# A change to a kernel

A Trainium2 kernel in Tile for eight cores. Each change is traced through the code before it is run; then its result is given, and at the end why.

## The inputs

From the reference program:

~~~python
D_MODEL = 1024
BATCH = 1
SEQ = 1024
DEPTH = 1
CHUNK = 64
D_MIX = D_MODEL
M_HEADS = 4
M_WIDTH = D_MIX // 2
M_HEAD_DIM = M_WIDTH // M_HEADS
CONV_K = 4
A_HEAD_DIM = 64
A_WIDTH = D_MIX - M_WIDTH
A_HEADS = A_WIDTH // A_HEAD_DIM
A_KV_HEADS = 2
A_GROUPS = A_HEADS // A_KV_HEADS
WINDOW = 128
W_CHUNKS = WINDOW // CHUNK
REL_BUCKETS = 32
REL_MAX_DIST = 128
N_GROUPS = 4
EXPERTS_PER_GROUP = 4
N_EXPERTS = N_GROUPS * EXPERTS_PER_GROUP
TOP_K_INNER = 2
D_EXPERT = 512
RMS_EPS = 1e-6
PROJ_SIZES = (M_WIDTH, M_WIDTH, M_WIDTH, M_WIDTH, M_HEADS, M_HEADS,
              A_WIDTH, A_KV_HEADS * A_HEAD_DIM, A_KV_HEADS * A_HEAD_DIM)
PROJ_WIDTH = sum(PROJ_SIZES)
F_GATE_OFFSET = 4 * M_WIDTH + M_HEADS
kernel_name = "hymba_mlstm_swa_sink_hier_moe"
_drawn_inputs = setup_float32
def setup_float32(seed: int = 0) -> dict:
    key = jax.random.key(0)
    ks = jax.random.split(key, 20)
    f32 = jnp.float32
    nrm = lambda k, shape, sc: jax.random.normal(k, shape, f32) * sc
    b_in = nrm(ks[2], (DEPTH, PROJ_WIDTH), 0.02)
    b_in = b_in.at[:, F_GATE_OFFSET:F_GATE_OFFSET + M_HEADS].add(jnp.linspace(3.0, 6.0, M_HEADS))
    return {
        "x": nrm(ks[0], (BATCH, SEQ, D_MODEL), 1.0),
        "norm_mix": 1.0 + nrm(ks[1], (DEPTH, D_MODEL), 0.02),
        "w_in": nrm(ks[3], (DEPTH, D_MODEL, PROJ_WIDTH), D_MODEL ** -0.5),
        "b_in": b_in,
        "conv_qk": nrm(ks[4], (DEPTH, CONV_K, 2 * M_WIDTH), CONV_K ** -0.5),
        "mlstm_norm": 1.0 + nrm(ks[5], (DEPTH, M_WIDTH), 0.02),
        "sinks": nrm(ks[6], (DEPTH, A_HEADS), 0.5),
        "rel_bias": nrm(ks[7], (REL_BUCKETS, A_HEADS), 0.5),
        "w_out": nrm(ks[8], (DEPTH, D_MIX, D_MODEL), D_MIX ** -0.5),
        "norm_ffn": 1.0 + nrm(ks[9], (DEPTH, D_MODEL), 0.02),
        "w_grp": nrm(ks[10], (DEPTH, D_MODEL, N_GROUPS), D_MODEL ** -0.5),
        "b_grp": nrm(ks[11], (DEPTH, N_GROUPS), 0.01),
        "w_er": nrm(ks[12], (DEPTH, D_MODEL, N_EXPERTS), D_MODEL ** -0.5),
        "b_er": nrm(ks[13], (DEPTH, N_EXPERTS), 0.01),
        "w_gate": nrm(ks[14], (DEPTH, N_EXPERTS, D_MODEL, D_EXPERT), D_MODEL ** -0.5),
        "w_up": nrm(ks[15], (DEPTH, N_EXPERTS, D_MODEL, D_EXPERT), D_MODEL ** -0.5),
        "w_down": nrm(ks[16], (DEPTH, N_EXPERTS, D_EXPERT, D_MODEL), D_EXPERT ** -0.5),
        "norm_final": 1.0 + nrm(ks[17], (D_MODEL,), 0.02),
    }
def setup_float32(seed=0):
    import zlib
    import numpy as np
    out = dict(_drawn_inputs(seed))
    spreads = {}
    factors = {'mlstm_norm': 3.302,
     'sinks': 8.0,
     'b_grp': 15.47,
     'b_er': 20.486,
     'norm_final': 8.258,
     'norm_ffn': 3.346}
    for name, (base, spread) in spreads.items():
        noise = np.random.default_rng([zlib.crc32(name.encode()), seed]).standard_normal(out[name].shape)
        drawn = base * np.exp(spread * noise) if base else spread * noise
        out[name] = __import__('jax').numpy.asarray(drawn.astype(out[name].dtype))
    for name, factor in factors.items():
        out[name] = (out[name] * factor).astype(out[name].dtype)
    return out
def setup_inputs():
    return {k: jnp.asarray(v).astype(jnp.bfloat16) for k, v in setup_float32(0).items()}
~~~

## The kernel

This version passes the check below. Parts that the changes do not touch are left out, as marked.

~~~python
import numpy as np
import ml_dtypes
import concourse.bass as bass
from concourse import mybir
from concourse.replica_groups import PhysicalAddress, get_dma_mask_from_physical, logical_to_physical_core_id
from concourse.kernels.custom_comms.mesh import tile_mesh_allgather_device, tile_mesh_alltoall_device
BF = mybir.dt.bfloat16
F32 = mybir.dt.float32
F16 = mybir.dt.float16
U32 = mybir.dt.uint32
AF = mybir.ActivationFunctionType
ALU = mybir.AluOpType
AX = mybir.AxisListType
G = [list(range(8))]
EIGHT = ("core_a", "core_b", "hbm")
NEG = -1.0e30
NW = 3
KAPPA = 0.25 * 128.0 ** -0.5
def input_shard_spec():
    return {
        "rel_bias": (None, ("core_a", "core_b")),
        "sinks": (None, ("core_a", "core_b")),
    }
def _buckets():
    def small(n):
        if n < 8:
            return n
        for lim, b in ((12, 8), (16, 9), (23, 10), (32, 11), (46, 12), (64, 13), (91, 14)):
            if n < lim:
                return b
        return 15
    return [small(abs(i - 191)) + (16 if i > 191 else 0) for i in range(320)]
def _consts():
    b = np.zeros((128, 352), np.float32)
    b[:, 0:128] = np.eye(128)
    b[:, 128:256] = (np.arange(128)[:, None] < np.arange(128)[None, :])
    b[:, 256:320] = np.arange(64)
    b[:, 320:336] = np.arange(16)
    b[:, 336:352] = np.arange(16) // 4
    oh = np.zeros((32, 320), np.float32)
    for i, k in enumerate(_buckets()):
        oh[k, i] = 1.0
    pt = np.zeros((8, 128, 2), np.float32)
    for p in range(8):
        pt[p, :, 0] = p % 2
        pt[p, :, 1] = 0.0 if p % 2 else NEG
    bf = ml_dtypes.bfloat16
    return b.astype(bf), oh.astype(bf), pt
def kernel(tc, ins, outs):
    nc = tc.nc
    V, S, T, PL, SY = nc.vector, nc.scalar, nc.tensor, nc.gpsimd, nc.sync
    cb_np, oh_np, pt_np = _consts()
    cb_d = nc.inline_tensor(cb_np, name="cb")
    oh_d = nc.inline_tensor(oh_np, name="oh")
    pt_d = nc.inline_tensor(pt_np, name="ptab")
    bias_d = nc.dram_tensor("bias_scr", [128, 2, 320], F32)
    pid = nc.partition_id()
    half = pid % 2
    head = pid // 2
    kvh = pid // 4
    x_d = ins["x"][0]
    with tc.sbuf_pool(name="sb", bufs=1) as sb, tc.psum_pool(name="ps", bufs=8) as pp, \
            tc.sbuf_pool(name="wk", bufs=2) as wk:
        from contextlib import ExitStack
        es_a = ExitStack()
        es_b = ExitStack()
        PERS = {"iou", "rbf", "onesq", "cbs", "rows", "cfs", "xown", "nffb", "nfin", "wo", "wg0", "wg1", "wu0", "wu1", "wd0", "wd1", "onesf",
                "onesb", "epst", "cols", "rb", "wr", "wrf", "mra", "mrm"}
        es_1 = ExitStack()
        P1 = {"xa0", "xa1", "xa2", "xa3", "xh", "wqk", "wtl", "dg", "Rb", "bbc", "ball"} | {f"xh{k}" for k in range(8)} | {f"xl{k}" for k in range(8)}
        cur = [es_a.enter_context(tc.sbuf_pool(name="pa", bufs=1))]
        pa1 = es_1.enter_context(tc.sbuf_pool(name="pa1", bufs=1))
        def mk(name, shape, dt=F32):
            return (sb if name in PERS else pa1 if name in P1 else cur[0]).tile(shape, dt, name=name, tag=name)
        def ps(shape=(128, 512), dt=F32):
            return pp.tile(list(shape), dt, name="psb", tag="psb")
        S.preload_act_table_set("natural_log_exp_and_others")
        cb = mk("cbs", [128, 352], BF)
        SY.dma_start(out=cb[:], in_=cb_d[:, :])
        identb, ut = cb[:, 0:128], cb[:, 128:256]
        xt_ = []
        for j in range(4):
            t = mk(f"xa{j}", [128, 1024], BF)
            SY.dma_start(out=t[:], in_=x_d[bass.ds(half * 512 + 128 * j, 128), :])
            xt_.append(t)
        xh = mk("xh", [128, 1024], BF)
        SY.dma_start(out=xh[:], in_=x_d[bass.ds(half * 384, 128), :])
        xs = [xh] + xt_
        rows = mk("rows", [32, 128], BF)
        SY.dma_start(out=rows[0:8, :], in_=ins["norm_mix"][0].rearrange("(a b) -> a b", b=128))
        SY.dma_start(out=rows[8:16, :], in_=ins["norm_ffn"][0].rearrange("(a b) -> a b", b=128))
        SY.dma_start(out=rows[16:20, :], in_=ins["mlstm_norm"][0].rearrange("(a b) -> a b", b=128))
        SY.dma_start(out=rows[20:22, :], in_=ins["b_in"][0, 0:1024].rearrange("(a b) -> a b", b=512)[:, bass.ds(head * 128, 128)])
        SY.dma_start(out=rows[22:26, :], in_=ins["conv_qk"][0, :, bass.ds(head * 128, 128)])
        SY.dma_start(out=rows[26:30, :], in_=ins["conv_qk"][0, :, bass.ds(head * 128 + 512, 128)])
        ball = mk("ball", [1, 2824], BF)
        SY.dma_start(out=ball[:], in_=ins["b_in"][:, :])
        oh = mk("ohs", [32, 320], BF)
        SY.dma_start(out=oh[:], in_=oh_d[:, :])
        relb = mk("relb", [32, 2], BF)
        SY.dma_start(out=relb[:], in_=ins["rel_bias"][:, :])
        w_d = ins["w_in"][0].rearrange("(k p) c -> p k c", p=128)
        wqk = mk("wqk", [128, 8, 256], BF)
        wtl = mk("wtl", [128, 8, 520], BF)
        SY.dma_start(out=wtl[:, :, 0:128], in_=w_d[:, :, bass.ds(head * 128 + 1024, 128)])
        SY.dma_start(out=wtl[:, :, 128:136], in_=w_d[:, :, 2048:2056])
        SY.dma_start(out=wqk[:, :, 128:256], in_=w_d[:, :, bass.ds(head * 128 + 512, 128)])
        SY.dma_start(out=wqk[:, :, 0:128], in_=w_d[:, :, bass.ds(head * 128, 128)])
        SY.dma_start(out=wtl[:, :, 136:264], in_=w_d[:, :, bass.ds(head * 128 + 2056, 128)])
        SY.dma_start(out=wtl[:, :, 264:328], in_=w_d[:, :, bass.ds(kvh * 64 + 2568, 64)])
        SY.dma_start(out=wtl[:, :, 328:392], in_=w_d[:, :, bass.ds(kvh * 64 + 2696, 64)])
        SY.dma_start(out=wtl[:, :, 392:520], in_=w_d[:, :, bass.ds(head * 128 + 1536, 128)])
        flag = mk("flag", [128, 2], F32)
        SY.dma_start(out=flag[:], in_=pt_d[bass.ds(pid, 1), :, :].rearrange("a p c -> (a p) c"))
        sink = mk("sink", [128, 2], BF)
        SY.dma_start(out=sink[:], in_=ins["sinks"][:, :].to_broadcast([128, 2]))
        xown = mk("xown", [128, 1024], BF)
        wr = mk("wr", [128, 8, 20], BF)
        rb = mk("rb", [128, 20], BF)
        nffb = mk("nffb", [128, 1024], BF)
        nfin = mk("nfin", [128, 1024], BF)
        es_m = ExitStack()
        es_m.enter_context(tc.manual_schedule(engines={mybir.EngineType.SP, mybir.EngineType.PE, mybir.EngineType.Activation, mybir.EngineType.DVE}))
        onesf = mk("onesf", [128, 128], F32)
        V.memset(onesf[:], 1.0)
        onesq = mk("onesq", [128, 128], BF)
        PL.memset(onesq[:], 1.0)
        onesb = mk("onesb", [1, 128], BF)
        V.memset(onesb[:], 1.0)
# ... lines 130 to 133 left out
        fum = mk("fum", [65, 512], F32)
        PL.memset(fum[:], 0.0)
        sel3 = mk("sel3", [65, 3], F32)
        PL.memset(sel3[:], 0.0)
        for n in range(3):
            PL.memset(sel3[32 * n:32 * n + 1, n:n + 1], 1.0)
        one5 = mk("one512", [1, 512], F32)
        PL.memset(one5[:], 1.0)
        cf = mk("cfs", [128, 224], F32)
        PL.tensor_copy(cf[:, 0:128], cb[:, 0:128])
        PL.tensor_copy(cf[:, 128:224], cb[:, 256:352])
        identf, iota64, iota16, grp16 = cf[:, 0:128], cf[:, 128:192], cf[:, 192:208], cf[:, 208:224]
        iou = mk("iou", [128, 32], U32)
        PL.tensor_copy(iou[:], cb[:, 320:352])
        wrf = mk("wrf", [128, 8, 24], F32)
        PL.memset(wrf[:], 0.0)
        rbf = mk("rbf", [128, 24], F32)
        PL.memset(rbf[:], -3.0e38)
        id16 = mk("id16", [128, 128], F16)
        PL.tensor_copy(id16[:], cb[:, 0:128])
        ss = mk("ss", [128, 5], F32)
        for t in (1, 2, 3, 4, 0):
            j = wk.tile([128, 1024], BF, name="junk")
            if t in (2, 4):
                V.scalar_tensor_tensor(j[:], xs[t][:], 1.0, xs[t][:], ALU.mult, ALU.mult, accum_out=ss[:, t:t + 1])
            else:
                S.activation(j[:], xs[t][:], AF.Square, accum_out=ss[:, t:t + 1])
        rstd = mk("rstd", [128, 5], F32)
        S.activation(rstd[:], ss[:], AF.Ln, bias=eps, scale=1.0 / 1024)
        S.activation(rstd[:], rstd[:], AF.Exp, scale=-0.5)
        cps = ps([128, 32], BF)
        T.transpose(cps[:, 0:30], rows[0:30, :], identb[0:30, 0:30])
        cols = mk("cols", [128, 32], F32)
        V.tensor_copy(cols[:, 0:30], cps[:, 0:30])
# ... lines 168 to 171 left out
        for o, n, src in bofs:
            V.tensor_copy(brow[:, o:o + n], ball[:, src:src + n] if isinstance(src, int) else ball[:, bass.ds(src, n)])
        xh_, xl_ = [], []
        tps = {}
        def xtrans(k):
            p = ps([128, 640], BF)
            for t in range(5):
                T.transpose(p[:, t * 128:(t + 1) * 128], xs[t][:, k * 128:(k + 1) * 128], identb)
            tps[k] = p
        wmp = ps()
        for _ in range(24):
            T.matmul(wmp[:, 0:128], identb, identb, start=True, stop=True)
        xtrans(0)
        xtrans(1)
        dg = mk("dg", [128, 5, 128], F32)
        V.tensor_tensor(dg[:], identf.rearrange("p (a c) -> p a c", a=1).to_broadcast([128, 5, 128]),
                        rstd[:].rearrange("p (a c) -> p a c", c=1).to_broadcast([128, 5, 128]), ALU.mult)
        Rb = mk("Rb", [128, 640], F32)
        pr = [ps(), ps()]
        T.matmul(pr[0][:, 0:384], onesf[:], dg[:, 0:3, :].rearrange("p a c -> p (a c)"), start=True, stop=True)
        T.matmul(pr[1][:, 0:256], onesf[:], dg[:, 3:5, :].rearrange("p a c -> p (a c)"), start=True, stop=True)
        S.copy(Rb[:, 0:384], pr[0][:, 0:384])
# ... lines 194 to 201 left out
        BW = SY.dma_start(out=bias_d[:, :, :], in_=bsk[:])
# ... lines 203 to 207 left out
        SY.dma_start(out=bias[:], in_=bass.AP(bias_d, 127, [[639, 128], [320, 2], [1, 192]]))
        SY.dma_start(out=xown[:], in_=x_d.rearrange("(a s) d -> s a d", s=8)[bass.ds(pid, 1), :, :].rearrange("s a d -> (s a) d"))
        SY.dma_start(out=rb[:, 0:4], in_=ins["b_grp"][:, :].to_broadcast([128, 4]))
        SY.dma_start(out=rb[:, 4:20], in_=ins["b_er"][:, :].to_broadcast([128, 16]))
        SY.dma_start(out=wr[:, :, 0:4], in_=ins["w_grp"][0].rearrange("(k p) c -> p k c", p=128))
        SY.dma_start(out=wr[:, :, 4:20], in_=ins["w_er"][0].rearrange("(k p) c -> p k c", p=128))
        SY.dma_start(out=nffb[:], in_=ins["norm_ffn"][:, :].to_broadcast([128, 1024]))
        wg, wu, wd = [], [], []
        def load_expert(e, after=None):
            for nm, lst, shp, src in (("wg", wg, [128, 8, 512], "w_gate"), ("wu", wu, [128, 8, 512], "w_up"), ("wd", wd, [128, 4, 1024], "w_down")):
                t = mk(f"{nm}{e}", shp, BF)
                d = SY.dma_start(out=t[:], in_=ins[src][0, bass.ds(pid * 2 + e, 1)].rearrange("a (k p) f -> p (a k) f", p=128))
                if after is not None:
                    tc.add_manual_dep(d.ins, after.ins.name, mybir.DependencyInfo(mybir.DependencyClass.Sync, mybir.DependencyReason.DATA), reason="late weights")
                lst.append(t)
            return d
# ... lines 224 to 234 left out
        pv = [ps([128, 2, 136]), ps([128, 2, 136])]
        def mm1(k):
            hl = (xh_[k], xl_[k])
            for t in range(4):
                for i in range(2):
                    if k == 0 and i == 0 and t % 2 == 0:
                        T.matmul(pv[t // 2][:], onesb[:], brow[:, 0:136].rearrange("p (a c) -> p a c", a=1).to_broadcast([1, 2, 136]), start=True, stop=False)
                    T.matmul(pv[t // 2][:, t % 2, :], hl[i][:, 128 + t * 128:256 + t * 128], wtl[:, k, 0:136], start=False, stop=(k == 7 and i == 1 and t % 2 == 1))
            for c in (1, 0):
                w = wqk[:, k, c * 128:(c + 1) * 128]
                for i in range(2):
                    T.matmul(pqk[c][:], w, hl[i][:, 128:640], start=(k == 0 and i == 0), stop=(k == 7 and i == 1))
        tmps = {}
        def lo_part(k):
            (PL if k % 2 else V).tensor_sub(xl_[k][:], tmps[k][:], xh_[k][:])
        for k in range(8):
            tmps[k] = wk.tile([128, 640], F32, name="xtmp", bufs=3)
# ... lines 252 to 287 left out
        V.tensor_scalar(pre[0][:, 0:3], pre[0][:, 0:3], flag[:, 0:1], None, ALU.mult)
        def cw(c, j):
            return cols[:, 22 + 4 * c + j:23 + 4 * c + j]
        def conv(c):
            for j in range(1, 4):
                V.scalar_tensor_tensor(cvs[c][:], pre[c][:, j:j + 512], cw(c, j), cvs[c][:], ALU.mult, ALU.add)
# ... lines 294 to 299 left out
        za = [mk(f"za{t}", [128, 2, 256], F16) for t in range(3)]
        def zt(t):
            return za[2][:, 0, :] if t == 0 else za[(t - 1) // 2][:, (t - 1) % 2, :]
        def att_proj(ts):
            p = ps([128, 2, 256])
            c0 = 264 if ts[0] == 0 else 136
            n = len(ts)
            T.matmul(p[:, 0:n, 0:392 - c0], onesb[:], brow[:, c0:392].rearrange("p (a c) -> p a c", a=1).to_broadcast([1, n, 392 - c0]), start=True, stop=False)
            for m, t in enumerate(ts):
                for k in range(8):
                    T.matmul(p[:, m, 0:392 - c0], xh_[k][:, t * 128:(t + 1) * 128], wtl[:, k, c0:392], start=False, stop=(k == 7 and m == n - 1))
            return p
# ... lines 312 to 337 left out
        for t in range(4):
            T.transpose(pk[:, t * 128:(t + 1) * 128], kT[:, t * 128:(t + 1) * 128], identf)
        def conv_step(c, j):
            V.scalar_tensor_tensor(cvs[c][:], pre[c][:, j:j + 512], cw(c, j), cvs[c][:], ALU.mult, ALU.add)
        conv_step(0, 1)
# ... lines 343 to 352 left out
        pq = pp.tile([64, 2, 512], F16, name="psq", tag="psb")
# ... lines 354 to 358 left out
        pkk = pp.tile([64, 640], F16, name="pskk", tag="psb")
# ... lines 360 to 364 left out
        T.matmul(po_[:], onesb[:], brow[:, 392:520].rearrange("p (a c) -> p a c", a=1).to_broadcast([1, 4, 128]), start=True, stop=False)
        def o_proj(t):
            sl = slice(128 + t * 128, 256 + t * 128)
            for k in range(8):
                for i in range(2):
                    T.matmul(po_[:, t, :], (xh_[k], xl_[k])[i][:, sl], wtl[:, k, 392:520], start=False, stop=(k == 7 and i == 1 and t == 3))
# ... lines 371 to 378 left out
        PT = mk("PTa", [128, 8, 256], F16)
        psc = {}
        def score_mm(i):
            psc[i] = ps([128, 2, 192])
            for h in range(2):
                T.matmul(psc[i][:, h, :], aqT[:, h, i * 128:(i + 1) * 128], akT[:, 64 + 128 * i:256 + 128 * i], start=True, stop=True)
        def score_add(i):
            V.scalar_tensor_tensor(sc[:, 2 * i:2 * i + 2, :], psc[i][:], 0.125, (bias0 if i == 0 else bias)[:], ALU.mult, ALU.add)
        def row_max(b):
            r = slice(4 * b, 4 * b + 4)
            mxb = mx[:, 2 * b:2 * b + 2, :].rearrange("p a b -> p (a b)")
            V.tensor_reduce(mxb, sc[:, r, :], AX.X, ALU.max)
            V.tensor_max(mxb, mxb, sinkf[:, 2 * b:2 * b + 2, :].rearrange("p a b -> p (a b)"))
            V.tensor_scalar(nmx[:, r], mxb, -1.0, None, ALU.mult)
            V.tensor_add(es[:, r], sinkf[:, 2 * b:2 * b + 2, :].rearrange("p a b -> p (a b)"), nmx[:, r])
        def soft_exp(b):
            for g in range(4 * b, 4 * b + 4):
                S.activation(Pm[:, g, 64:256], sc[:, g, :], AF.Exp, bias=nmx[:, g:g + 1], accum_out=sm[:, g:g + 1])
# ... lines 397 to 423 left out
        D = []
# ... lines 425 to 431 left out
        to = cvs[1][:].rearrange("p (a c) -> p a c", a=4)
# ... lines 433 to 436 left out
        es_1.close()
        cur[0] = es_a.enter_context(tc.sbuf_pool(name="pa2", bufs=1, reuse_waits="tile"))
        PL.tensor_tensor(wrf[:, :, 0:4], wr[:, :, 0:4], nf_c.rearrange("p (a c) -> p a c", c=1).to_broadcast([128, 8, 4]), ALU.mult)
        PL.tensor_tensor(wrf[:, :, 8:24], wr[:, :, 4:20], nf_c.rearrange("p (a c) -> p a c", c=1).to_broadcast([128, 8, 16]), ALU.mult)
        PL.tensor_copy(rbf[:, 0:4], rb[:, 0:4])
        PL.tensor_copy(rbf[:, 8:24], rb[:, 4:20])
        def w_mm(b):
            w = 512 - 128 * b
            p = ps()
            T.matmul(p[:, 0:w], kT[:, b * 128:(b + 1) * 128], qT[:, b * 128:512], start=True, stop=True)
            t = mk(f"W{b}", [128, w], F32)
            V.tensor_mul(t[:], p[:, 0:w], D[b][:])
            Wt.append(t)
        def pt_mm(i):
            p = pp.tile([128, 2, 256], F16, name="pspt", tag="psb")
            for h in range(2):
                for u in range(2):
                    T.transpose(p[:, h, u * 128:(u + 1) * 128], Pm[:, 2 * i + h, u * 128:(u + 1) * 128], id16[:])
            (S.copy if i % 2 else V.tensor_copy)(PT[:, 2 * i:2 * i + 2, :], p[:])
# ... lines 456 to 462 left out
        pn = [ps(), ps()]
        def intra(j):
            o = pn[j // 2][:, (j % 2) * 129:(j % 2) * 129 + 129]
            for b in range(j + 1):
                T.matmul(o, Wt[b][:, (j - b) * 128:(j - b + 1) * 128], vaug[:, b, :], start=(b == 0), stop=(b == j))
# ... lines 468 to 506 left out
        for j in range(4):
            jk = wk.tile([128, 128], F32, name="jk")
# ... lines 509 to 523 left out
        load_expert(1, mixw)
        SY.dma_start(out=nfin[:], in_=ins["norm_final"].rearrange("(a d) -> a d", a=1).to_broadcast([128, 1024]))
        mrm = mk("mrm", [64, 8, 128], F32)
        tile_mesh_alltoall_device(tc, mrm[:], mixm[:], "R (q S) i f -> S (i q) R f", replica_groups=G, stream="mixm")
        es_a.close()
        cur[0] = es_b.enter_context(tc.sbuf_pool(name="pb", bufs=1, reuse_waits="tile"))
        wk2 = es_b.enter_context(tc.sbuf_pool(name="wk2", bufs=2, reuse_waits="tile"))
        po2 = [ps(), ps()]
        for hf in range(2):
            T.matmul(po2[hf][:], identb, xown[:, hf * 512:(hf + 1) * 512], start=True, stop=False)
        for part, mr in ((1, mra), (0, mrm)):
            mTh = mk(f"mTh{part}", [128, 4, 128], BF)
            mTl = mk(f"mTl{part}", [128, 4, 128], BF)
            p = ps([128, 4, 128])
            for h in range(4):
                for hf in range(2):
                    T.transpose(p[:, h, hf * 64:(hf + 1) * 64], mr[:, 2 * h + hf, :], identf[0:64, 0:64])
            if part == 0:
                tm = mk("tm", [128, 4, 128], F32)
                V.tensor_tensor(tm[:], p[:], ml_c.rearrange("p (a o) -> p a o", o=1).to_broadcast([128, 4, 128]), ALU.mult)
                S.copy(mTh[:], tm[:])
                V.tensor_sub(mTl[:], tm[:], mTh[:])
            else:
                S.copy(mTh[:], p[:])
                V.tensor_sub(mTl[:], p[:], mTh[:])
            for i, mt in enumerate((mTh, mTl)):
                for k in range(4):
                    for hf in range(2):
                        T.matmul(po2[hf][:], mt[:, k, :], wo[:, 4 * part + k, hf * 512:(hf + 1) * 512], start=False, stop=(part == 0 and k == 3 and i == 1))
        x1 = mk("x1", [128, 1024], F32)
        V.tensor_copy(x1[:, 0:512], po2[0][:])
        S.copy(x1[:, 512:1024], po2[1][:])
        hw = mk("hw", [128, 1024], F32)
        PL.tensor_mul(hw[:, 0:512], x1[:, 0:512], nffb[:, 0:512])
        PL.tensor_mul(hw[:, 512:1024], x1[:, 512:1024], nffb[:, 512:1024])
        xnT = mk("xnT", [128, 8, 128], F32)
        for hb in range(2):
            p = ps([128, 4, 128])
            for k in range(4):
                T.transpose(p[:, k, :], x1[:, (4 * hb + k) * 128:(4 * hb + k + 1) * 128], identf)
            (S.copy if hb else V.tensor_copy)(xnT[:, 4 * hb:4 * hb + 4, :], p[:])
        s2 = mk("s2", [128, 4], F32)
        j = wk2.tile([128, 1024], F32, name="junkf", bufs=1)
        S.activation(j[:], x1[:], AF.Square, accum_out=s2[:, 0:1])
        S.activation(s2[:, 1:2], s2[:, 0:1], AF.Ln, bias=eps, scale=1.0 / 1024)
        S.activation(s2[:, 1:2], s2[:, 1:2], AF.Exp, scale=-0.5)
# ... lines 570 to 573 left out
        lg = mk("lg", [128, 24], F32)
        V.scalar_tensor_tensor(lg[:], p[:, 0:24], r2, rbf[:], ALU.mult, ALU.add)
        hn2 = mk("hn2", [128, 1024], BF)
        S.activation(hn2[:], hw[:], AF.Copy, scale=r2)
# ... lines 578 to 582 left out
        V.tensor_tensor(sel[:], iou[:, 16:32], gidx[:, 0:1].to_broadcast([128, 16]), ALU.not_equal)
        V.scalar_tensor_tensor(sel[:], sel[:], -3.0e38, lg[:, 8:24], ALU.mult, ALU.add)
        e8 = mk("e8", [128, 8], F32)
        eidx = mk("eidx", [128, 8], U32)
        V.max(e8[:], sel[:])
        V.max_index(eidx[:], e8[:], sel[:])
        A = mk("A", [128, 2, 16], F32)
# ... lines 590 to 593 left out
        p = ps()
        T.matmul(p[:, 0:16], ut, Ab[:], start=True, stop=True)
        rk = mk("rk", [128, 16], F32)
        V.scalar_tensor_tensor(rk[:], p[:, 0:16], 1.0, Ab[:], ALU.add, ALU.mult)
        NS = 16 * NW
        rke = rk[:].rearrange("p (s e o) -> p e s o", e=2, o=1)
        Pk = [mk(f"Pk{e}", [128, 8, NS], BF) for e in range(2)]
        for e in range(2):
            V.tensor_tensor(Pk[e][:], rke[:, e].to_broadcast([128, 8, NS]),
                            iota64[:, 1:NS + 1].rearrange("p (o c) -> p o c", o=1).to_broadcast([128, 8, NS]), ALU.is_equal)
        pg = mk("pg", [128, 4], F32)
        V.tensor_scalar(pg[:, 3:4], g8[:, 0:1], -1.0, None, ALU.mult)
        ge = mk("ge", [128, 4], F32)
        S.activation(ge[:], lg[:, 0:4], AF.Exp, bias=pg[:, 3:4], accum_out=pg[:, 0:1])
        w2 = mk("w2", [128, 4], F32)
        V.tensor_sub(w2[:, 0:1], e8[:, 1:2], e8[:, 0:1])
        S.activation(w2[:, 1:2], w2[:, 0:1], AF.Exp)
        pn = ps()
        T.matmul(pn[:, 0:16], onesq[:], Ab[:], start=True, stop=True)
        cnt = mk("cnt", [16, 16], F32)
        S.copy(cnt[:], pn[0:16, 0:16])
        cntr = mk("cntr", [16, 8, 2], F32)
        tile_mesh_alltoall_device(tc, cntr[:], cnt[:].rearrange("p (s e) -> p s e", e=2), replica_groups=G, stream="cnt")
        rcv = []
        for e in range(2):
            snd = mk(f"snd{e}", [128, 8, 8, NS], BF)
            for k in range(8):
                p = ps([128, 8, NS])
                T.matmul(p[:], hn2[:, k * 128:(k + 1) * 128], Pk[e][:], start=True, stop=True)
                (S.copy if k % 2 else V.tensor_copy)(snd[:, :, k, :], p[:])
            r = mk(f"rcv{e}", [128, 8, 8, NS], BF)
            tile_mesh_alltoall_device(tc, r[:].rearrange("p r k c -> p r (k c)"), snd[:].rearrange("p r k c -> p r (k c)"), replica_groups=G, stream=f"x{e}")
            rcv.append(r)
        Pg = mk("Pg", [128, 2, NW, 8, 16], BF)
        V.tensor_scalar(w2[:, 2:3], w2[:, 1:2], 1.0, None, ALU.add)
        V.tensor_mul(w2[:, 2:3], w2[:, 2:3], pg[:, 0:1])
        V.reciprocal(w2[:, 2:3], w2[:, 2:3])
        V.tensor_mul(w2[:, 3:4], w2[:, 2:3], w2[:, 1:2])
        gw = mk("gw", [128, 16], F32)
        V.tensor_scalar(gw[:], A[:, 0, :], w2[:, 2:3], None, ALU.mult)
        V.scalar_tensor_tensor(gw[:], A[:, 1, :], w2[:, 3:4], gw[:], ALU.mult, ALU.add)
        gwe = gw[:].rearrange("p (s e o) -> p e s o", e=2, o=1)
        for e in range(2):
            for w in range(NW):
                V.tensor_tensor(Pg[:, e, w], Pk[e][:, :, w * 16:(w + 1) * 16], gwe[:, e].to_broadcast([128, 8, 16]), ALU.mult)
        PTm = mk("PTm", [128, 2 * NW, 128], BF)
        for g in range(2 * NW):
            p = ps([128, 128], BF)
            T.transpose(p[:], Pg[:, g // NW, g % NW].rearrange("p s c -> p (s c)"), identb)
            (S.copy if g % 2 else V.tensor_copy)(PTm[:, g, :], p[:])
        cmx = mk("cmx", [16, 2], F32)
        V.tensor_reduce(cmx[:], cntr[:].rearrange("p r e -> p e r"), AX.X, ALU.max)
        cmi = mk("cmi", [16, 4], U32)
        V.tensor_copy(cmi[:, 0:2], cmx[:])
        V.tensor_reduce(cmx[0:1, 0:1], cnt[0:1, :], AX.X, ALU.max)
        V.tensor_copy(cmi[0:1, 2:3], cmx[0:1, 0:1])
        ENG3 = (mybir.EngineType.PE, mybir.EngineType.Activation, mybir.EngineType.DVE)
        need = [nc.values_load(cmi[0:1, e:e + 1], engines=ENG3, min_val=0, max_val=128) for e in range(2)]
        ysb = [mk(f"ysb{e}", [128, NW, 1024], BF) for e in range(2)]
        yrc = [mk(f"yrc{e}", [128, NW, 1024], BF) for e in range(2)]
        for e in range(2):
            PL.memset(ysb[e][:, 2:NW, :], 0.0)
        def ffn(e, w0, nw):
            n = nw * 128
            hT = wk2.tile([128, 4, nw, 8, 16], BF, name=f"hT{nw}")
            for f in range(4):
                pgt, pup = ps([128, 8, nw * 16]), ps([128, 8, nw * 16])
                for pt, wt in ((pgt, wg[e]), (pup, wu[e])):
                    for k in range(8):
                        T.matmul(pt[:], wt[:, k, f * 128:(f + 1) * 128], rcv[e][:, :, k, w0 * 16:(w0 + nw) * 16], start=(k == 0), stop=(k == 7))
                sg = wk2.tile([128, 8, nw * 16], F32, name=f"sg{nw}")
                S.activation(sg[:], pgt[:], AF.Silu)
                V.tensor_mul(hT[:, f].rearrange("p w r c -> p r w c"), sg[:].rearrange("p r (w c) -> p r w c", c=16),
                             pup[:].rearrange("p r (w c) -> p r w c", c=16))
            pd = [[ps() for hf in range(2)] for w in range(nw)]
            for f in range(4):
                for w in range(nw):
                    for hf in range(2):
                        T.matmul(pd[w][hf][:], hT[:, f, w].rearrange("p r c -> p (r c)"), wd[e][:, f, hf * 512:(hf + 1) * 512], start=(f == 0), stop=(f == 3))
            for w in range(nw):
                for hf in range(2):
                    (S.copy if hf else V.tensor_copy)(ysb[e][:, w0 + w, hf * 512:(hf + 1) * 512], pd[w][hf][:])
        po3 = [ps(), ps()]
        def combine(e):
            for w in range(NW):
                for hf in range(2):
                    T.matmul(po3[hf][:], PTm[:, e * NW + w, :], yrc[e][:, w, hf * 512:(hf + 1) * 512], start=(e == 0 and w == 0), stop=(e == 1 and w == NW - 1))
        for e in range(2):
            ffn(e, 0, 2)
            for w in range(2, NW):
                with tc.If(need[e] > 16 * w):
                    ffn(e, w, 1)
            tile_mesh_alltoall_device(tc, yrc[e][:], ysb[e][:], "R (S c) g f -> S (R c) g f", replica_groups=G, stream=f"y{e}")
        H = (slice(0, 512), slice(512, 1024))
        over = nc.values_load(cmi[0:1, 2:3], engines=ENG3 + (mybir.EngineType.SP,), min_val=0, max_val=128)
        with tc.If(over > NS):
            gov = mk("gov", [128, 16], F32)
            V.tensor_scalar(gov[:], rk[:], float(NS) + 0.5, None, ALU.is_ge)
            V.tensor_mul(gov[:], gov[:], gw[:])
            hn2T = cur[0].tile([128, 8, 128], BF, name="hn2T", tag="snd1")
            for k in range(8):
                p = ps([128, 128], BF)
                T.transpose(p[:], hn2[:, k * 128:(k + 1) * 128], identb)
                V.tensor_copy(hn2T[:, k, :], p[:])
            cni = mk("cni", [1, 16], U32)
            V.tensor_copy(cni[:], cnt[0:1, :])
            for ex in range(16):
              mine = nc.values_load(cni[0:1, ex:ex + 1], engines=ENG3 + (mybir.EngineType.SP,), min_val=0, max_val=128)
              with tc.If(mine > NS):
                SY.dma_start(out=wg[0][:], in_=ins["w_gate"][0, ex].rearrange("(k p) f -> p k f", p=128))
                SY.dma_start(out=wu[0][:], in_=ins["w_up"][0, ex].rearrange("(k p) f -> p k f", p=128))
                SY.dma_start(out=wd[0][:], in_=ins["w_down"][0, ex].rearrange("(k p) f -> p k f", p=128))
                hO = wk2.tile([128, 4, 128], BF, name="hO")
                for f in range(4):
                    pgt, pup = ps(), ps()
                    for pt, wt in ((pgt, wg[0]), (pup, wu[0])):
                        for k in range(8):
                            T.matmul(pt[:, 0:128], wt[:, k, f * 128:(f + 1) * 128], hn2T[:, k, :], start=(k == 0), stop=(k == 7))
                    sg = wk2.tile([128, 8, 16], F32, name="sg1")
                    sgf = sg[:].rearrange("p r c -> p (r c)")
                    S.activation(sgf, pgt[:, 0:128], AF.Silu)
                    V.tensor_mul(hO[:, f, :], sgf, pup[:, 0:128])
                for hf in range(2):
                    p = ps()
                    for f in range(4):
                        T.matmul(p[:], hO[:, f, :], wd[0][:, f, H[hf]], start=(f == 0), stop=(f == 3))
                    V.scalar_tensor_tensor(x1[:, H[hf]], p[:], gov[:, ex:ex + 1], x1[:, H[hf]], ALU.mult, ALU.add)
        S.preload_act_table_set("natural_log_exp_and_others")
        combine(0)
        combine(1)
        x2 = mk("x2", [128, 1024], F32)
        for hf in range(2):
            V.tensor_add(x2[:, H[hf]], po3[hf][:], x1[:, H[hf]])
        s3 = mk("s3", [128, 4], F32)
        xf = cur[0].tile([128, 1024], F32, name="xf", tag="snd0")
        for hf in range(2):
            j = wk2.tile([128, 512], F32, name="jf", bufs=1)
            S.activation(j[:], x2[:, H[hf]], AF.Square, accum_out=s3[:, hf:hf + 1])
            V.tensor_mul(xf[:, H[hf]], x2[:, H[hf]], nfin[:, H[hf]])
        V.tensor_add(s3[:, 2:3], s3[:, 0:1], s3[:, 1:2])
        S.activation(s3[:, 3:4], s3[:, 2:3], AF.Ln, bias=eps, scale=1.0 / 1024)
        S.activation(s3[:, 3:4], s3[:, 3:4], AF.Exp, scale=-0.5)
        ob = mk("ob", [128, 1024], BF)
        S.activation(ob[:, H[0]], xf[:, H[0]], AF.Copy, scale=s3[:, 3:4])
        V.tensor_scalar(ob[:, H[1]], xf[:, H[1]], s3[:, 3:4], None, ALU.mult)
        oa = [cur[0].tile([128, n, 1024], BF, name=f"oall{g}", tag=f"oall{g}") for g, n in enumerate((3, 4))]
        with tc.collective(replica_groups=G, shared_outs=[oa[0][:], oa[1][:]], sems=2, stream="out") as cc:
            for arm in tc.SwitchCoreId([mybir.EngineType.Pool], n=256):
                me = int(arm.logical)
                base = me - me % 8
                root = logical_to_physical_core_id(base, arm.node_id_4)
                dst = PhysicalAddress.from_phys(root, node_id=arm.node_id_4)
                def mask(r):
                    return get_dma_mask_from_physical(logical_to_physical_core_id(base + r, arm.node_id_4), root)
                r = me - base
                if r:
                    g = 0 if r < 4 else 1
                    cc.remote_dma(oa[g][:, r - 1 - 3 * g, :], ob[:], remote_sem=cc.sems[g], pid=dst.pnc, routing_id=dst.rid, dma_engine_mask=mask(r))
                else:
                    cc.wait_entry_barrier(synchronizes=[])
                    for g, rr in enumerate((range(1, 4), range(4, 8))):
                        cc.wait_inc(cc.sems[g], sum(bin(mask(r)).count("1") for r in rr), acquire=[oa[g][:]])
        with tc.If(pid == 0):
            out_v = outs[0][0].rearrange("(a r) d -> a r d", r=8)
            SY.dma_start(out=out_v[:, 0:1, :], in_=ob[:].rearrange("p (a d) -> p a d", a=1))
            SY.dma_start(out=out_v[:, 1:4, :], in_=oa[0][:])
            SY.dma_start(out=out_v[:, 4:8, :], in_=oa[1][:])
        es_m.close()
        es_b.close()
~~~

## The check

Each version is built for the chip and then run in the instruction-level simulator with its race detector on. The run must end, and the outputs must be finite and agree with the reference within bounds. A version can fail by a data race, a semaphore race, a deadlock, NaN or inf, wrong values, a read of memory that it has not written, or a refusal by the build. The simulator fills memory that was never written with NaN and refuses most reads of bytes that still belong to an earlier tile. Tile gives a tile its slot at its first write; tiles of one tag take their slots in the order in which the code first writes them, while other ready work may be reordered; a deadlock over slots is found when the kernel is built.

## Change 1, to the kernel above

~~~diff
--- before.py
+++ after.py
@@ -59,9 +59,11 @@
     head = pid // 2
     kvh = pid // 4
     x_d = ins["x"][0]
-    with tc.sbuf_pool(name="sb", bufs=1) as sb, tc.psum_pool(name="ps", bufs=8) as pp, \
-            tc.sbuf_pool(name="wk", bufs=2) as wk:
+    with tc.sbuf_pool(name="sb", bufs=1) as sb, tc.sbuf_pool(name="wk", bufs=2) as wk:
         from contextlib import ExitStack
+        es_p = ExitStack()
+        pp = es_p.enter_context(tc.psum_pool(name="ps", bufs=8))
+        psp = [pp]
         es_a = ExitStack()
         es_b = ExitStack()
         PERS = {"iou", "rbf", "onesq", "cbs", "rows", "cfs", "xown", "nffb", "nfin", "wo", "wg0", "wg1", "wu0", "wu1", "wd0", "wd1", "onesf",
@@ -73,7 +75,7 @@
         def mk(name, shape, dt=F32):
             return (sb if name in PERS else pa1 if name in P1 else cur[0]).tile(shape, dt, name=name, tag=name)
         def ps(shape=(128, 512), dt=F32):
-            return pp.tile(list(shape), dt, name="psb", tag="psb")
+            return psp[0].tile(list(shape), dt, name="psb", tag="psb")
         S.preload_act_table_set("natural_log_exp_and_others")
         cb = mk("cbs", [128, 352], BF)
         SY.dma_start(out=cb[:], in_=cb_d[:, :])
@@ -636,11 +638,6 @@
         for e in range(2):
             for w in range(NW):
                 V.tensor_tensor(Pg[:, e, w], Pk[e][:, :, w * 16:(w + 1) * 16], gwe[:, e].to_broadcast([128, 8, 16]), ALU.mult)
-        PTm = mk("PTm", [128, 2 * NW, 128], BF)
-        for g in range(2 * NW):
-            p = ps([128, 128], BF)
-            T.transpose(p[:], Pg[:, g // NW, g % NW].rearrange("p s c -> p (s c)"), identb)
-            (S.copy if g % 2 else V.tensor_copy)(PTm[:, g, :], p[:])
         cmx = mk("cmx", [16, 2], F32)
         V.tensor_reduce(cmx[:], cntr[:].rearrange("p r e -> p e r"), AX.X, ALU.max)
         cmi = mk("cmi", [16, 4], U32)
@@ -648,11 +645,14 @@
         V.tensor_reduce(cmx[0:1, 0:1], cnt[0:1, :], AX.X, ALU.max)
         V.tensor_copy(cmi[0:1, 2:3], cmx[0:1, 0:1])
         ENG3 = (mybir.EngineType.PE, mybir.EngineType.Activation, mybir.EngineType.DVE)
-        need = [nc.values_load(cmi[0:1, e:e + 1], engines=ENG3, min_val=0, max_val=128) for e in range(2)]
-        ysb = [mk(f"ysb{e}", [128, NW, 1024], BF) for e in range(2)]
-        yrc = [mk(f"yrc{e}", [128, NW, 1024], BF) for e in range(2)]
-        for e in range(2):
-            PL.memset(ysb[e][:, 2:NW, :], 0.0)
+        H = (slice(0, 512), slice(512, 1024))
+        YN = ((NW,), (2, NW - 2))
+        ysb = [[mk(f"ysb{e}{a}", [128, n, 1024], BF) for a, n in enumerate(YN[e])] for e in range(2)]
+        yrc = [[mk(f"yrc{e}{a}", [128, n, 1024], BF) for a, n in enumerate(YN[e])] for e in range(2)]
+        PL.memset(ysb[0][0][:, 2:NW, :], 0.0)
+        PL.memset(ysb[1][1][:], 0.0)
+        def yslot(y, e, w):
+            return y[0][0][:, w, :] if e == 0 else y[1][w // 2][:, w % 2, :]
         def ffn(e, w0, nw):
             n = nw * 128
             hT = wk2.tile([128, 4, nw, 8, 16], BF, name=f"hT{nw}")
@@ -672,20 +672,38 @@
                         T.matmul(pd[w][hf][:], hT[:, f, w].rearrange("p r c -> p (r c)"), wd[e][:, f, hf * 512:(hf + 1) * 512], start=(f == 0), stop=(f == 3))
             for w in range(nw):
                 for hf in range(2):
-                    (S.copy if hf else V.tensor_copy)(ysb[e][:, w0 + w, hf * 512:(hf + 1) * 512], pd[w][hf][:])
-        po3 = [ps(), ps()]
-        def combine(e):
-            for w in range(NW):
+                    (S.copy if hf else V.tensor_copy)(yslot(ysb, e, w0 + w)[:, hf * 512:(hf + 1) * 512], pd[w][hf][:])
+        es_p.close()
+        psp[0] = es_b.enter_context(tc.psum_pool(name="ps6", bufs=6, reuse_waits="tile"))
+        pacc = es_b.enter_context(tc.psum_pool(name="ps2", bufs=2, reuse_waits="tile"))
+        po3 = [pacc.tile([128, 512], F32, name="po3", tag="po3") for hf in range(2)]
+        def combine(e, w0, w1):
+            for w in range(w0, w1):
                 for hf in range(2):
-                    T.matmul(po3[hf][:], PTm[:, e * NW + w, :], yrc[e][:, w, hf * 512:(hf + 1) * 512], start=(e == 0 and w == 0), stop=(e == 1 and w == NW - 1))
-        for e in range(2):
-            ffn(e, 0, 2)
-            for w in range(2, NW):
-                with tc.If(need[e] > 16 * w):
-                    ffn(e, w, 1)
-            tile_mesh_alltoall_device(tc, yrc[e][:], ysb[e][:], "R (S c) g f -> S (R c) g f", replica_groups=G, stream=f"y{e}")
-        H = (slice(0, 512), slice(512, 1024))
-        over = nc.values_load(cmi[0:1, 2:3], engines=ENG3 + (mybir.EngineType.SP,), min_val=0, max_val=128)
+                    T.matmul(po3[hf][:], PTm[:, e * NW + w, :], yslot(yrc, e, w)[:, H[hf]], start=False, stop=(e == 1 and w == NW - 1))
+        def back(e, a):
+            tile_mesh_alltoall_device(tc, yrc[e][a][:], ysb[e][a][:], "R (S c) g f -> S (R c) g f", replica_groups=G, stream=f"y{e}{a}")
+        for hf in range(2):
+            T.matmul(po3[hf][:], identf, x1[:, H[hf]], start=True, stop=False)
+        ffn(0, 0, 2)
+        PTm = mk("PTm", [128, 2 * NW, 128], BF)
+        for g in range(2 * NW):
+            p = ps([128, 128], BF)
+            T.transpose(p[:], Pg[:, g // NW, g % NW].rearrange("p s c -> p (s c)"), identb)
+            (S.copy if g % 2 else V.tensor_copy)(PTm[:, g, :], p[:])
+        need = [nc.values_load(cmi[0:1, e:e + 1], engines=ENG3, min_val=0, max_val=128) for e in range(1)]
+        with tc.If(need[0] > 32):
+            ffn(0, 2, 1)
+        back(0, 0)
+        ffn(1, 0, 2)
+        back(1, 0)
+        need.append(nc.values_load(cmi[0:1, 1:2], engines=ENG3, min_val=0, max_val=128))
+        with tc.If(need[1] > 32):
+            ffn(1, 2, 1)
+        back(1, 1)
+        combine(0, 0, NW)
+        ENG5 = ENG3 + (mybir.EngineType.SP, mybir.EngineType.Pool)
+        over = nc.values_load(cmi[0:1, 2:3], engines=ENG5, min_val=0, max_val=128)
         with tc.If(over > NS):
             gov = mk("gov", [128, 16], F32)
             V.tensor_scalar(gov[:], rk[:], float(NS) + 0.5, None, ALU.is_ge)
@@ -697,47 +715,45 @@
                 V.tensor_copy(hn2T[:, k, :], p[:])
             cni = mk("cni", [1, 16], U32)
             V.tensor_copy(cni[:], cnt[0:1, :])
-            for ex in range(16):
-              mine = nc.values_load(cni[0:1, ex:ex + 1], engines=ENG3 + (mybir.EngineType.SP,), min_val=0, max_val=128)
-              with tc.If(mine > NS):
-                SY.dma_start(out=wg[0][:], in_=ins["w_gate"][0, ex].rearrange("(k p) f -> p k f", p=128))
-                SY.dma_start(out=wu[0][:], in_=ins["w_up"][0, ex].rearrange("(k p) f -> p k f", p=128))
-                SY.dma_start(out=wd[0][:], in_=ins["w_down"][0, ex].rearrange("(k p) f -> p k f", p=128))
-                hO = wk2.tile([128, 4, 128], BF, name="hO")
-                for f in range(4):
-                    pgt, pup = ps(), ps()
-                    for pt, wt in ((pgt, wg[0]), (pup, wu[0])):
-                        for k in range(8):
-                            T.matmul(pt[:, 0:128], wt[:, k, f * 128:(f + 1) * 128], hn2T[:, k, :], start=(k == 0), stop=(k == 7))
-                    sg = wk2.tile([128, 8, 16], F32, name="sg1")
-                    sgf = sg[:].rearrange("p r c -> p (r c)")
-                    S.activation(sgf, pgt[:, 0:128], AF.Silu)
-                    V.tensor_mul(hO[:, f, :], sgf, pup[:, 0:128])
-                for hf in range(2):
-                    p = ps()
+            with tc.For_i(0, 16) as ex:
+                mine = nc.values_load(cni[0:1, bass.ds(ex, 1)], engines=ENG5, min_val=0, max_val=128)
+                with tc.If(mine > NS):
+                    SY.dma_start(out=wg[0][:], in_=ins["w_gate"][0, bass.ds(ex, 1)].rearrange("a (k p) f -> p (a k) f", p=128))
+                    SY.dma_start(out=wu[0][:], in_=ins["w_up"][0, bass.ds(ex, 1)].rearrange("a (k p) f -> p (a k) f", p=128))
+                    SY.dma_start(out=wd[0][:], in_=ins["w_down"][0, bass.ds(ex, 1)].rearrange("a (k p) f -> p (a k) f", p=128))
+                    hO = wk2.tile([128, 4, 128], BF, name="hO")
                     for f in range(4):
-                        T.matmul(p[:], hO[:, f, :], wd[0][:, f, H[hf]], start=(f == 0), stop=(f == 3))
-                    V.scalar_tensor_tensor(x1[:, H[hf]], p[:], gov[:, ex:ex + 1], x1[:, H[hf]], ALU.mult, ALU.add)
+                        pgt, pup = ps(), ps()
+                        for pt, wt in ((pgt, wg[0]), (pup, wu[0])):
+                            for k in range(8):
+                                T.matmul(pt[:, 0:128], wt[:, k, f * 128:(f + 1) * 128], hn2T[:, k, :], start=(k == 0), stop=(k == 7))
+                        sg = wk2.tile([128, 8, 16], F32, name="sg1")
+                        sgf = sg[:].rearrange("p r c -> p (r c)")
+                        S.activation(sgf, pgt[:, 0:128], AF.Silu)
+                        V.tensor_mul(hO[:, f, :], sgf, pup[:, 0:128])
+                    yo = wk2.tile([128, 1024], F32, name="yo", bufs=1)
+                    for hf in range(2):
+                        p = ps()
+                        for f in range(4):
+                            T.matmul(p[:], hO[:, f, :], wd[0][:, f, H[hf]], start=(f == 0), stop=(f == 3))
+                        V.tensor_scalar(yo[:, H[hf]], p[:], gov[:, bass.ds(ex, 1)], None, ALU.mult)
+                        T.matmul(po3[hf][:], identf, yo[:, H[hf]], start=False, stop=False)
         S.preload_act_table_set("natural_log_exp_and_others")
-        combine(0)
-        combine(1)
-        x2 = mk("x2", [128, 1024], F32)
-        for hf in range(2):
-            V.tensor_add(x2[:, H[hf]], po3[hf][:], x1[:, H[hf]])
+        combine(1, 0, NW)
         s3 = mk("s3", [128, 4], F32)
         xf = cur[0].tile([128, 1024], F32, name="xf", tag="snd0")
         for hf in range(2):
             j = wk2.tile([128, 512], F32, name="jf", bufs=1)
-            S.activation(j[:], x2[:, H[hf]], AF.Square, accum_out=s3[:, hf:hf + 1])
-            V.tensor_mul(xf[:, H[hf]], x2[:, H[hf]], nfin[:, H[hf]])
+            S.activation(j[:], po3[hf][:], AF.Square, accum_out=s3[:, hf:hf + 1])
+            V.tensor_mul(xf[:, H[hf]], po3[hf][:], nfin[:, H[hf]])
         V.tensor_add(s3[:, 2:3], s3[:, 0:1], s3[:, 1:2])
         S.activation(s3[:, 3:4], s3[:, 2:3], AF.Ln, bias=eps, scale=1.0 / 1024)
         S.activation(s3[:, 3:4], s3[:, 3:4], AF.Exp, scale=-0.5)
         ob = mk("ob", [128, 1024], BF)
         S.activation(ob[:, H[0]], xf[:, H[0]], AF.Copy, scale=s3[:, 3:4])
         V.tensor_scalar(ob[:, H[1]], xf[:, H[1]], s3[:, 3:4], None, ALU.mult)
-        oa = [cur[0].tile([128, n, 1024], BF, name=f"oall{g}", tag=f"oall{g}") for g, n in enumerate((3, 4))]
-        with tc.collective(replica_groups=G, shared_outs=[oa[0][:], oa[1][:]], sems=2, stream="out") as cc:
+        oa = cur[0].tile([128, 7, 1024], BF, name="oall", tag="oall")
+        with tc.collective(replica_groups=G, shared_outs=[oa[:, g, :] for g in range(7)], sems=7, stream="out") as cc:
             for arm in tc.SwitchCoreId([mybir.EngineType.Pool], n=256):
                 me = int(arm.logical)
                 base = me - me % 8
@@ -747,16 +763,15 @@
                     return get_dma_mask_from_physical(logical_to_physical_core_id(base + r, arm.node_id_4), root)
                 r = me - base
                 if r:
-                    g = 0 if r < 4 else 1
-                    cc.remote_dma(oa[g][:, r - 1 - 3 * g, :], ob[:], remote_sem=cc.sems[g], pid=dst.pnc, routing_id=dst.rid, dma_engine_mask=mask(r))
+                    cc.remote_dma(oa[:, r - 1, :], ob[:], remote_sem=cc.sems[r - 1], pid=dst.pnc, routing_id=dst.rid, dma_engine_mask=mask(r))
                 else:
                     cc.wait_entry_barrier(synchronizes=[])
-                    for g, rr in enumerate((range(1, 4), range(4, 8))):
-                        cc.wait_inc(cc.sems[g], sum(bin(mask(r)).count("1") for r in rr), acquire=[oa[g][:]])
+                    for g in range(7):
+                        cc.wait_inc(cc.sems[g], bin(mask(g + 1)).count("1"), acquire=[oa[:, g, :]])
         with tc.If(pid == 0):
             out_v = outs[0][0].rearrange("(a r) d -> a r d", r=8)
-            SY.dma_start(out=out_v[:, 0:1, :], in_=ob[:].rearrange("p (a d) -> p a d", a=1))
-            SY.dma_start(out=out_v[:, 1:4, :], in_=oa[0][:])
-            SY.dma_start(out=out_v[:, 4:8, :], in_=oa[1][:])
+            SY.dma_start(out=out_v[:, 0, :], in_=ob[:])
+            for g in (0, 3, 1, 4, 2, 5, 6):
+                (SY if g < 3 else S).dma_start(out=out_v[:, g + 1, :], in_=oa[:, g, :])
         es_m.close()
         es_b.close()
~~~

### Trace

1. Hunks in order.
 - The PSUM pool `ps` (8 bufs) moves into `es_p`; `ps()` allocates from `psp[0]`.
 - The `PTm` transposes move after `ffn(0, 0, 2)`.
 - `ysb`/`yrc` become lists: e=0 one tile of 3 slabs, e=1 tiles of 2 and 1.
 - `es_p.close()`, then pools `ps6` (6 banks) and `ps2` (2 banks, tag `po3`).
 - `po3` starts with `identf` × `x1`; `combine` uses `start=False` throughout; one return exchange becomes two for e=1.
 - The overflow path becomes `tc.For_i(0, 16)` and adds `yo` into `po3` by matmul.
 - `x2` goes; the final norm reads `po3`.
 - `oa` becomes one tile of 7 slabs with 7 semaphores; output stores are split between SP and ACT.

2. PSUM pools. Is a tile of the old pool touched after `es_p.close()`? The direct users, `psq`, `pskk` and `pspt`, come earlier. The last users before the close are the `snd` products, evacuated into `snd[:, :, k, :]`, and `pn`, copied to `cnt`. `ffn` is defined before the close but calls `ps()` at run time, after `psp[0]` is replaced. 6 + 2 = 8 banks of 2 KiB, the whole of PSUM. Both new pools carry `reuse_waits="tile"`, the argument already given to `pb` and `wk2`, so new tiles wait for the old ones on their bytes. Whether it means the same for PSUM is not printed; a residual risk.

3. Do 6 slots starve `ffn`? For nw=2 each f takes `pgt` and `pup`, both read by Silu and the multiply in the same trip. f=0 uses 2 slots, f=1 two more, f=2 two more, f=3 waits for f=0's, whose readers need only `sg` and `hT`. Then `pd` takes 4, each freed by its copy. No tile held in `psb` waits on a later `psb` tile. `PTm` needs one slot per g, copied at once. `po3` is in its own pool and cannot block. Closed.

4. Accumulation in `po3`. First write: `T.matmul(po3[hf][:], identf, x1[:, H[hf]], start=True, stop=False)`, 128 partitions × 512 fp32 columns, one full bank per half. The Trainium skill's PSUM page says a first matmul clears the written-bits of its bank and quadrants and overwrites; later ones add. Each bank holds only this group, so no other start clears it. Then `combine(0, 0, 3)` adds w=0,1,2 with g=0,1,2; `combine(1, 0, 3)` adds g=3,4,5, and `stop` is true at e=1, w=2. Between them only the optional `yo` products add. Total = x1 + overflow + both experts, as `x2` was. Is x1 complete at the first write? `x1` is written by the two copies from `po2`, and no longer altered later, so reading it early loses nothing. Operands: fp32 with fp32, then bf16 with bf16, summed in fp32.

5. Slab indices. `YN = ((3,), (2, 1))`. `yslot` e=0: `y[0][0][:, w, :]`. e=1: w=0 and 1 give `y[1][0][:, 0]` and `[:, 1]`; w=2 gives `y[1][1][:, 0]`. Writers: `ffn(0,0,2)` fills slabs 0 and 1, the memset fills slab 2, and `ffn(0,2,1)` replaces it if `need[0] > 32`. For e=1, `ffn(1,0,2)` fills tile 0 and the memset of `ysb[1][1]` fills tile 1. Every byte exchanged is written before `back`. `back(1, 0)` runs before the conditional third window, but it sends tile 0 only. The threshold 32 equals the old `16 * w` at w=2.

6. Later `PTm` and loads. `Pg` is built on DVE before the first `ffn`; `combine(0)` comes after the `PTm` copies. `cmi` columns 0, 1 and 2 are written before their loads. The lists `need[0]` and appended `need[1]` exist before their `If`s.

7. Engine order under the manual schedule. PE runs the seed, ffn 0, transposes, branch, ffn 1, branch, then `combine(0)`, which waits for `yrc[0][0]`. Does any core hold back its `back(0,0)` contribution until it receives another core's? The sends read `ysb` only, which precedes every combine on PE, ACT and DVE. The e=1 sends too read only `ysb[1]`, also before. No cross-core cycle through this data.

8. Overflow path. Does Pool follow the loop? `over` and `mine` are loaded on `ENG5`, which includes SP and Pool, so every engine has the branch value; the Pool load of `over` comes after the exchanges in program order. `yo` is fully written per half before its matmul; `p` is PSUM read by DVE into SBUF, and the pointer scalar `gov[:, bass.ds(ex, 1)]` is [128,1]. `wg[0]` is overwritten only after all `ffn(0, ...)` calls, and the next trip's overwrite is beyond the loop's back-edge barrier. Conditional adds into `po3` with `start=False` hit bits set by the seed. Could the loop's semaphore reset meet the pending e=1 exchange? Tile owns loop resets and waits, but how its custom exchange semaphores are treated is not printed; it matters only when `over > 48`. With 16 experts and two picks among 128 tokens the mean is 16 per expert, and the added biases are modest, so a count above 48 looks unlikely, though not excluded. The build still has to accept a dynamic column in `values_load` and in the scalar operand; neither page nor print denies it.

9. Final norm. `S.activation(j[:], po3[hf][:], ...)` and `V.tensor_mul(xf[:, H[hf]], po3[hf][:], nfin...)` both read one bank from two engines. The Trainium skill's PSUM page says even two readers collide in one bank and quadrant. Is it ordered? Both access the same tile, and Tile serialises any same-bank pair of two engines within a tensor, so it adds the edge. DVE has one PSUM input, `nfin` being SBUF; legal. `stop` is before both reads. `xf` still fits tag `snd0` (4096 bytes against 8·8·48·2 = 6144).

10. Space. `x2` leaves (4 KiB), `yo` arrives with `bufs=1` (4 KiB); `ysb`, `yrc` and `oa` keep their bytes. Net growth is none.

11. Output gather. Core r writes `oa[:, r - 1, :]` and raises `sems[r - 1]`; core 0 waits on `sems[g]` for popcount of `mask(g + 1)`. r=1: slab 0, sem 0; r=4: slab 3, sem 3; r=7: slab 6, sem 6. One sender per semaphore, so no other increment can satisfy a wait, and each wait acquires exactly its slab. Readers: `out_v[:, g + 1, :]` from `oa[:, g, :]`, for g = 0,3,1,4,2,5,6, all seven once, with row 0 from `ob`. Shapes are [128,1024] on both sides. ACT may issue plain DMAs: the DMA page names SP and ACT as hardware issuers. Nothing reads unwritten slabs on other cores because of `tc.If(pid == 0)`.

12. Weighing. No certain fault appeared. The riskiest new access is the pair of reads of `po3` by ACT and DVE, closed by Tile's same-bank ordering within one tile; the seed with `start=True` closes the accumulation. Residual doubts are the builder's acceptance of the dynamic loop body and of pool replacement in PSUM. The forecast is a pass.

Verdict before the run: it passes the check (chance of passing: 75 in 100).

### Result

The version passed the check.

## Why change 1 passed

A near version deadlocked:

~~~text
concourse.bass_interp.DeadlockException: Deadlock detected!
Tile psb_1348 (needed by I-1346, BassTileConditionalBlock from kernel.py::690) is waiting for a slot of tag 'psb' (without tag= or offset=, a tile's tag is its name) of pool 'ps' (bufs=8); only 2 of that tag's slots are held (by psb_1202, psb_1203), but this control-flow block can't start until as many are free as its body uses.
If the tiles on a line above must be live at the same time, raise bufs= for their tag or give some of them another tag.
[cut]
~~~

From that version to this one:

~~~diff
--- before.py
+++ after.py
@@ -60,7 +60,9 @@
     kvh = pid // 4
     x_d = ins["x"][0]
-    with tc.sbuf_pool(name="sb", bufs=1) as sb, tc.psum_pool(name="ps", bufs=8) as pp, \
-            tc.sbuf_pool(name="wk", bufs=2) as wk:
+    with tc.sbuf_pool(name="sb", bufs=1) as sb, tc.sbuf_pool(name="wk", bufs=2) as wk:
         from contextlib import ExitStack
+        es_p = ExitStack()
+        pp = es_p.enter_context(tc.psum_pool(name="ps", bufs=8))
+        psp = [pp]
         es_a = ExitStack()
         es_b = ExitStack()
@@ -74,5 +76,5 @@
             return (sb if name in PERS else pa1 if name in P1 else cur[0]).tile(shape, dt, name=name, tag=name)
         def ps(shape=(128, 512), dt=F32):
-            return pp.tile(list(shape), dt, name="psb", tag="psb")
+            return psp[0].tile(list(shape), dt, name="psb", tag="psb")
         S.preload_act_table_set("natural_log_exp_and_others")
         cb = mk("cbs", [128, 352], BF)
@@ -672,5 +674,8 @@
                 for hf in range(2):
                     (S.copy if hf else V.tensor_copy)(yslot(ysb, e, w0 + w)[:, hf * 512:(hf + 1) * 512], pd[w][hf][:])
-        po3 = [ps(), ps()]
+        es_p.close()
+        psp[0] = es_b.enter_context(tc.psum_pool(name="ps6", bufs=6, reuse_waits="tile"))
+        pacc = es_b.enter_context(tc.psum_pool(name="ps2", bufs=2, reuse_waits="tile"))
+        po3 = [pacc.tile([128, 512], F32, name="po3", tag="po3") for hf in range(2)]
         def combine(e, w0, w1):
             for w in range(w0, w1):
~~~

The weak point is that `po3` now lives across runtime blocks. The seed `T.matmul(po3[hf][:], identf, x1[:, H[hf]], start=True, stop=False)` is its first write, so it takes two PSUM slots before `ffn(0, 0, 2)` and holds them until the final norm.

The near version had `po3 = [ps(), ps()]` on tag `psb` with 8 bufs. The two held tiles, `psb_1202` and `psb_1203`, are `po3`: it is the only pair of that tag written before the block and still needed after it. That leaves 6 free. The waiting block is `If(need[0] > 32)`: it stands on line 695 of this version, and the near version is 5 lines shorter up to there, which gives the message's line 690. Its `ffn(0, 2, 1)` takes four `pgt`/`pup` pairs and two `pd` tiles, 10 in all, so with 8 bufs the 6 free slots are fewer than the body uses. The held pair waits for matmuls after the block, so the block never starts and no program is built.

`pacc.tile([128, 512], F32, name="po3", tag="po3")` gives the pair its own two banks. The blocks then draw on `ps6`: the same body can use at most its 6 slots, and no tile holds one of them across a block. 6 + 2 is all 8 banks.

The original kernel also wrote `po3 = [ps(), ps()]`, but its first write was in `combine(0)`, after every conditional expert block, and a slot is given at first write.

On a chip. No chip run of this version is shown, and a pass in the simulator leaves that open.

The trace in hindsight. Step 3 decided it: the `ffn` tiles recycle through 6 slots and "`po3` is in its own pool and cannot block". It never asked what an `If` demands before it starts, which is the near version's failure, so the real risk closed only in part. Step 12 ranked the two readers of `po3` as riskiest instead.



Step 2's doubt on `reuse_waits` for a PSUM pool is settled as far as the build and the simulator go. Step 8's on a dynamic column in `values_load` and in the scalar operand is settled for the build alone, because whether the overflow body executed is not shown; for the same reason its doubt on the loop's semaphore reset stays open. Step 8's remark that a count above 48 looks unlikely was a guess.

To carry over. When an accumulator's first write moves ahead of a Tile `If` or loop, add the slots it holds to those that the block's body draws from the same tag; give it a tag or pool of its own if the block could not then get its slots.
